# A change to a kernel

A Trainium2 kernel in raw Bass. Each change is traced through the code before it is run; then its result is given, and at the end why.

## The inputs

From the reference program:

~~~python
D_MODEL = 1024
BATCH = 1
SEQ = 512
DEPTH = 2
N_A_LAYERS = DEPTH // 2
N_B_LAYERS = DEPTH - N_A_LAYERS
Q_BLOCK = 128
NEG_INF = -1e30
NORM_EPS = 1e-6
NSA_HEADS = 16
NSA_GROUPS = 4
NSA_HPG = NSA_HEADS // NSA_GROUPS
NSA_DH = 64
CMP_BLOCK = 32
CMP_STRIDE = 16
CMP_HIDDEN = 256
SLC_BLOCK = 64
SLC_TOP = 16
WINDOW = 512
FORCE_SCORE = 1e4
NSA_IN_WIDTH = NSA_HEADS * NSA_DH + 6 * NSA_GROUPS * NSA_DH + 3 * NSA_HEADS
MLA_HEADS = 8
QK_NOPE = 128
QK_ROPE = 64
MLA_V = 128
Q_LORA = 384
KV_LORA = 256
ROPE_THETA = 10000.0
FFN_HIDDEN = -(-8 * D_MODEL // (3 * 256)) * 256
_gather_bg = jax.vmap(jax.vmap(lambda src, idx: src[idx]))
N_MIXERS = 2
N_GDN_LAYERS = (DEPTH + N_MIXERS - 1) // N_MIXERS
N_GLA_LAYERS = DEPTH // N_MIXERS
CHUNK = 64
CONV_K = 4
GDN_HEADS = 8
GDN_DK = 128
GDN_DV = 256
GDN_KEY = GDN_HEADS * GDN_DK
GDN_VAL = GDN_HEADS * GDN_DV
GDN_QKV = 2 * GDN_KEY + GDN_VAL
GDN_IN = GDN_QKV + GDN_VAL + 2 * GDN_HEADS
GLA_HEADS = 4
GLA_DK = 128
GLA_DV = 256
def setup_inputs(seed=0):
    out = dict(first_inputs(seed))
    for name, value in second_inputs(seed + 1).items():
        if name != "x":
            out[name + "_2"] = value
    return out
def setup_inputs(seed=0):
    import zlib
    import numpy as np
    out = dict(_drawn_inputs(seed))
    spreads = {}
    factors = {'a_attn_norm': 3.999,
     'a_q_norm': 8.0,
     'a_kcmp_norm': 8.0,
     'a_kslc_norm': 8.0,
     'a_kwin_norm': 8.0,
     'a_cmp_pos_k': 8.0,
     'a_cmp_pos_v': 5.612,
     'a_cmp_k_b1': 8.0,
     'a_cmp_v_b1': 8.0,
     'kv_norm': 8.0,
     'kv_c_norm': 8.0,
     'kv_k_norm': 8.0,
     'b_attn_norm': 8.0,
     'b_q_a_norm': 8.0,
     'b_q_norm': 8.0,
     'gdn_norm_w_2': 8.0,
     'gla_b_gk_2': 6.682,
     'gla_norm_w_2': 8.0}
    for name, (base, spread) in spreads.items():
        noise = np.random.default_rng([zlib.crc32(name.encode()), seed]).standard_normal(out[name].shape)
        drawn = base * np.exp(spread * noise) if base else spread * noise
        out[name] = jnp.asarray(drawn.astype(out[name].dtype))
    for name, factor in factors.items():
        out[name] = (out[name] * factor).astype(out[name].dtype)
    return out
~~~

## The kernel

This version passes the check below. Parts that the changes do not touch are left out, as marked.

~~~python
from contextlib import ExitStack
import numpy as np
import concourse.bass as bass
from concourse import mybir
P = 128
F32, F32R = mybir.dt.float32, mybir.dt.float32r
ALU = mybir.AluOpType
ACT = mybir.ActivationFunctionType
AX_X = mybir.AxisListType.X
T = 512
D = 1024
TT = T // P
DC = D // P
# ... lines 14 to 23 left out
FFN = 2816
FC = FFN // P
GDN_HEADS, GDN_DK, GDN_DV = 8, 128, 256
# ... lines 27 to 29 left out
TILES = 16
PANEL = TILES * P
SLOTS = 4
# ... lines 33 to 61 left out
class Panels:
    def __init__(self):
        self.done = [0] * SLOTS
    def passed(self, slots, trips=1):
        for s in slots:
            self.done[s] += trips
# ... lines 68 to 71 left out
def build_in(nc, io, ctx):
    def sb(name, *shape):
        return ctx.enter_context(nc.sbuf_tensor(name + "_sb", [P, *shape], F32))
    def sb_parts(name, *shape):
        with nc.sbuf_tensor(name + "_sb", [P, *shape], F32) as plain:
            pass
        return plain, ctx.enter_context(nc.sbuf_tensor(name + "_parts", [P, *shape], F32R))
    half = [""]
    sems = {}
    def S(name):
        if name not in sems:
            sems[name] = nc.alloc_semaphore(name + half[0])
        return sems[name]
    xT = sb("xT", DC, T)
    hT, h_hi = sb_parts("hT", DC, T)
    ring, lo_ring = zip(*[sb_parts(f"panel{s}", TILES, P) for s in range(SLOTS)])
# ... lines 88 to 94 left out
    with nc.sbuf_tensor("arena_sb", [P, ARENA], F32) as arena:
        pass
    hi_ring = [ctx.enter_context(nc.sbuf_tensor(f"panel{s}_upper", [P, TILES, P], F32R)) for s in range(SLOTS)]
    h_lo = ctx.enter_context(nc.sbuf_tensor("h_lower", [P, DC, T], F32R))
    with nc.sbuf_tensor("late_sb", [P, ARENA - AFTER_SPLIT], F32) as late_plain:
# ... lines 100 to 130 left out
    landed = [nc.alloc_semaphore(f"panel{s}_landed") for s in range(SLOTS)]
    used = [nc.alloc_semaphore(f"panel{s}_used") for s in range(SLOTS)]
    split = [nc.alloc_semaphore(f"panel{s}_split") for s in range(SLOTS)]
    sp_panels, pe_panels, pe_splits, act_panels, dve_panels = [Panels() for _ in range(5)]
    def load_panel(sp, slot, src, tiles, i=0):
        sp.wait_ge(used[slot], sp_panels.done[slot] + i + 1)
        sp.dma_start(ring[slot][:, 0:tiles, :], src).then_inc(landed[slot], 16)
    def panel_ready(pe, slot, i=0):
        pe.wait_ge(landed[slot], (i + pe_panels.done[slot] + 1) * 16)
        return ring[slot]
    def panel_done(eng, panels, slot, i=0):
        eng.wait_ge(used[slot], panels.done[slot] + i + 2)
# ... lines 143 to 148 left out
    def low(out, src, hi, engine=nc.vector):
        return engine.tensor_tensor(out, src, hi.bitcast(F32), ALU.subtract)
# ... lines 151 to 155 left out
    def split_panel(dve, link, slot, i=0):
        dve.wait_ge(landed[slot], (i + dve_panels.done[slot] + 1) * 16)
        link(high(hi_ring[slot][:, :, :], ring[slot][:, :, :]))
        low(lo_ring[slot][:, :, :], ring[slot][:, :, :], hi_ring[slot][:, :, :]).then_inc(split[slot], 1)
    def split_ready(pe, slot, i=0):
        pe.wait_ge(split[slot], i + pe_splits.done[slot] + 1)
        return hi_ring[slot], lo_ring[slot]
    def spread4(m, n=TT):
        return m.rearrange("p (a b) -> p a b", a=1).broadcast_to([P, n, P])
    def token_sums(out, squares):
        for t in range(TT):
            for e, sq in enumerate(squares):
# ... lines 168 to 232 left out
    TURN_AT = {name: w for w, (name, _, _) in enumerate(TURNS)}
    def turn_bank(name):
        return TURNS[TURN_AT[name]][2]
    def read_count(w):
        return sum(engine == TURNS[w][1] for _, engine, _ in TURNS[:w + 1])
# ... lines 238 to 242 left out
        before = [u for u in range(w) if TURNS[u][2] == TURNS[w][2]]
# ... lines 244 to 248 left out
    STAGED_AT = {name: n for n, name in enumerate(STAGED)}
# ... lines 250 to 287 left out
    def ops_before(v):
        return sum(2 * len(STEP_PIECES[u % PAIR_STEPS]) for u in range(v))
# ... lines 290 to 295 left out
    def sp_nsa(sp):
        first = flat2(ring[0][:, :, :])
        def piece(n):
            cols = slice(n * 2 * KV_COLS, (n + 1) * 2 * KV_COLS)
            sp.dma_start(first[:, cols], io["nsa_w"][0, :, cols]).then_inc(landed[0] if n == 3 else S(f"n_piece{n}_landed"), 16)
# ... lines 301 to 327 left out
    def pe_nsa(pe):
        def parts_of(p):
            slot = nsa_slot(p)[0]
            return flat2(hi_ring[slot][:, :, :]), flat2(lo_ring[slot][:, :, :])
# ... lines 332 to 342 left out
        def unit(p, hb):
            slot, i = nsa_slot(p)
            if hb == 0:
                pe.wait_ge(split[slot], pe_splits.done[slot] + sum(q % SLOTS == slot and not N_W1 <= q < N_Q1 for q in range(1, p + 1)))
# ... lines 347 to 551 left out
        def out(n, chunks):
            slot = nsa_slot(N_OUT + n // 2)[0]
            for k in chunks:
                last = mm3(ps[:, n, :], (hi_ring[slot][:, n % 2 * DC + k, :], lo_ring[slot][:, n % 2 * DC + k, :]), (h_hi[:, k, :], h_lo[:, k, :]),
# ... lines 556 to 559 left out
        for q in range(4):
            p = N_OUT + q
            slot = nsa_slot(p)[0]
            pe.wait_ge(split[slot], pe_splits.done[slot] + sum(o % SLOTS == slot and not N_W1 <= o < N_Q1 for o in range(1, p + 1)))
# ... lines 564 to 577 left out
    def act_nsa(act):
# ... lines 579 to 582 left out
        def upper(p):
            slot, i = nsa_slot(p)
            act.wait_ge(landed[slot], (act_panels.done[slot] + i + 1) * 16)
            nc.scalar.copy(hi_ring[slot][:, :, :], ring[slot][:, :, :]).then_inc(S("n_upper"), 1)
        def stage(p, t):
            await_unit(act, act_panels, p, t // 2)
# ... lines 589 to 593 left out
        def square(p, hb):
            await_unit(act, act_panels, p, hb)
# ... lines 596 to 609 left out
        def save_values(p, t):
            await_unit(act, act_panels, p, t // 2)
# ... lines 612 to 614 left out
        def gelu(n):
            slot, i = nsa_slot(N_W1 + n // 2 * 2 + 1)
            panel_done(act, act_panels, slot, i)
# ... lines 618 to 628 left out
        def save_pc(g):
            await_turned(act, ("pc", g))
            nc.scalar.copy(pcT[:, g, :], ps[:, turn_bank(("pc", g)), :]).then_inc(S("n_read_a"), 1)
# ... lines 632 to 635 left out
        nc.scalar.copy(flat2(gate_hi[:, :, :]), gate_w).then_inc(S("n_gate_upper"), 1)
# ... lines 637 to 639 left out
        nc.scalar.copy(gate_rows, ps[0:3 * HEADS, turn_bank("gate_rows"), :]).then_inc(S("n_read_a"), 1)
# ... lines 641 to 712 left out
        def turned(v):
# ... lines 714 to 716 left out
            nc.scalar.copy(pT[v % 2][:, :, :], ps[:, 4:6, :]).then_inc(S("n_pT"), 1)
        def upper_o(pair):
            act.wait_ge(S("n_valued"), (pair + 1) * PAIR_STEPS)
            nc.scalar.copy(h_hi[:, pair, :], ps[:, 6 + pair % 2, :]).then_inc(S("n_o_upper"), 1)
# ... lines 721 to 744 left out
        nsa_passed(act_panels)
    def dve_nsa(dve, link):
        first, first_hi, first_lo = [flat2(r[0][:, :, :]) for r in (ring, hi_ring, lo_ring)]
        for k in range(DC):
            if k % 2 == 0:
                n = k // 2
                cols = slice(n * 2 * KV_COLS, (n + 1) * 2 * KV_COLS)
                if n == 3:
                    dve.wait_ge(landed[0], 16)
# ... lines 754 to 756 left out
                low(first_lo[:, cols], first[:, cols], first_hi[:, cols]).then_inc(S("n_piece_split"), 1)
# ... lines 758 to 762 left out
        def lower(p):
            slot, i = nsa_slot(p)
            dve.wait_ge(S("n_upper"), uppers.index(p) + 1)
            low(lo_ring[slot][:, :, :], ring[slot][:, :, :], hi_ring[slot][:, :, :]).then_inc(split[slot], 1)
        dve.wait_ge(S("n_gate_upper"), 1)
        low(flat2(gate_lo[:, :, :]), gate_w, flat2(gate_hi[:, :, :])).then_inc(S("n_gate_split"), 1)
# ... lines 769 to 824 left out
        def normed(p):
# ... lines 826 to 871 left out
        normed(N_KW)
# ... lines 873 to 875 left out
        normed(N_Q0)
# ... lines 877 to 899 left out
        normed(N_Q[1])
# ... lines 901 to 909 left out
        normed(N_Q[2])
# ... lines 911 to 947 left out
        def lower_out(n):
# ... lines 949 to 951 left out
            low(lo_ring[slot][:, rows, :], ring[slot][:, rows, :], hi_ring[slot][:, rows, :]).then_inc(split[slot] if n % 4 == 3 else S("n_out_lower"), 1)
        def lower_o(pair):
            dve.wait_ge(S("n_o_upper"), pair + 1)
            low(h_lo[:, pair, :], ps[:, 6 + pair % 2, :], h_hi[:, pair, :]).then_inc(S("n_o_split"), 1)
# ... lines 956 to 995 left out
    def pool_nsa(pool):
        def lower(p):
            slot, i = nsa_slot(p)
            wait_apart(pool, "n_upper", uppers.index(p) + 1)
            low(lo_ring[slot][:, :, :], ring[slot][:, :, :], hi_ring[slot][:, :, :], nc.gpsimd).then_inc(split[slot], 1)
# ... lines 1001 to 1005 left out
    KQ, HT = DC // 2, T // 2
    BLOCK_COLS = KQ * P
    X11, X21, X22, U1, T2, T3, T4 = range(7)
    def wide(pair):
        return [flat2(part[:, :, :]) for part in pair]
    def piece(pair, n):
        return [part[:, n * KQ * HT:(n + 1) * KQ * HT].rearrange("p (k t) -> p k t", k=KQ) for part in pair]
# ... lines 1013 to 1016 left out
    ahead6 = take(6 * KQ * HT, parts=True)
    fresh(AFTER_SPLIT)
    all14 = take(14 * KQ * HT, parts=True)
# ... lines 1020 to 1027 left out
    ffn_act = {f: [six[:, n, :] for n in range(6)] + later for f, later in ffn_act.items()}
    low_of = {"ffn0": {X11: (ahead6, 0), U1: (ahead6, 1), X21: (ahead6, 2), X22: (ahead6, 3), T2: (upper_half, 0), T3: (upper_half, 1), T4: (upper_half, 2)},
              "ffn1": {X11: (all14, 8), U1: (all14, 9), X21: (all14, 10), X22: (all14, 11), T2: (all14, 0), T3: (all14, 1), T4: (all14, 2)}}
    high_of = {"ffn0": {X11: (ahead6, 4), X21: (ahead6, 5), X22: (lower_half, 0), U1: (lower_half, 1), T2: (lower_half, 2), T3: (lower_half, 3), T4: (upper_half, 3)},
               "ffn1": {X11: (all14, 12), X21: (all14, 13), X22: (all14, 3), U1: (all14, 4), T2: (all14, 5), T3: (all14, 6), T4: (all14, 7)}}
    x_plain = {f: [piece(*low_of[f][x])[0] for x in range(7)] for f in low_of}
    x_low = {f: [piece(*low_of[f][x])[1] for x in range(7)] for f in low_of}
    x_high = {f: [piece(*high_of[f][x])[1] for x in range(7)] for f in high_of}
    x_by_halves = {"ffn0": (ahead6[0], 0), "ffn1": (all14[0], 8)}
    def act_parts(f, n):
        hi, lo = [flat2(part[f][(X11, X21)[n // 2]]) for part in (x_high, x_low)]
# ... lines 1039 to 1043 left out
    FFN_DOWN = FC // 2
    PLAIN_PANELS = 3
# ... lines 1046 to 1050 left out
    def gu_slot(f, b):
        return GU_SLOTS[f][b % 3]
    def gu_count(f, slot):
        return sum(gu_slot(f, b) == slot for b in range(FC))
    def down_slot(f, p):
        return DOWN_SLOTS[f][p % SLOTS]
    def down_nth(f, p):
        return gu_count(f, down_slot(f, p)) + p // SLOTS
    def ffn_passed(f, *counts):
        for panels in counts:
            for b in range(FC):
                panels.passed([gu_slot(f, b)])
            for p in range(FFN_DOWN):
                panels.passed([down_slot(f, p)])
    def ffn_split(f, p):
        return sum(gu_slot(f, b) == down_slot(f, p) for b in range(PLAIN_PANELS)) + p // SLOTS
    def nth(b):
        return b - PLAIN_PANELS + 1
    SUM_ORDER = ("s1", "s3", "s2", "s4")
    def summed(name, b):
        return (b - PLAIN_PANELS) * len(SUM_ORDER) + SUM_ORDER.index(name) + 1
    HIGH_ORDER = ("m11", "m12", "m22", "s1", "s3", "s2", "s4")
# ... lines 1073 to 1096 stand in the diff
        return n + (FFN_DONE[name] if f == "ffn1" else 0)
    X_HIGH_ORDER = (X11, X21, X22, U1, T3, T2, T4)
    X_LOW_ORDER = (X11, X21, U1, T2, T3, X22, T4)
    def block_of(ring_part, slot, n):
        return flat2(ring_part[slot][:, :, :])[:, n * BLOCK_COLS:(n + 1) * BLOCK_COLS]
    def weights(f, name, b):
        slot = gu_slot(f, b)
        if name in ("m11", "m12", "s3", "m22"):
            n = ("m11", "m12", "s3", "m22").index(name)
            return [block_of(r, slot, n) for r in (ring, lo_ring, hi_ring)]
        n = ("s1", "s2", "s4").index(name)
        if (b - PLAIN_PANELS) % 2 == 0:
            return [block_of(r, SUMS_SLOT, n) for r in (ring, lo_ring, hi_ring)]
        if n == 0:
            return [block_of(r, SUMS_SLOT, 3) for r in (ring, lo_ring, hi_ring)]
        return late_sums[0][:, n - 1, :], late_sums[1][:, n - 1, :], late_sums[1][:, n + 1, :]
    def sp_ffn(sp, f):
        src = io[f"{f}_gate_up_w"]
        for b in range(FC):
            slot, i = gu_slot(f, b), b // 3
            if b < PLAIN_PANELS:
                load_panel(sp, slot, src[b, :, :], TILES, i)
                continue
            whole = flat2(ring[slot][:, :, :])
            if b < 2 * PLAIN_PANELS:
                sp.wait_ge(used[slot], sp_panels.done[slot] + i + 1)
# ... lines 1123 to 1125 left out
            sp.wait_ge(used[slot], sp_panels.done[slot] + i + 1)
            sp.dma_start(whole[:, 2 * BLOCK_COLS:], src[b, :, 2 * BLOCK_COLS:]).then_inc(landed[slot], 16)
# ... lines 1128 to 1132 left out
    def bottom_landed(eng, panels, f, b):
        slot = gu_slot(f, b)
        eng.wait_ge(landed[slot], (panels.done[slot] + b // 3 + 1) * 16)
# ... lines 1136 to 1142 left out
    def dve_ffn_start(dve, link, f, gain, out_ready):
        x_hi, x_lo = ffn_x[f]
        for n in range(DC + 1):
# ... lines 1146 to 1158 left out
            if n == 4:
                dve.wait_ge(S("ffn_x_added"), after(f, "x_added", 4))
                dve.sem_inc(S("ffn_pair_free"))
                dve.sem_inc(S("ffn_pair_free"))
            if n == 6:
                dve.wait_ge(S("ffn_x_added"), after(f, "x_added", 6))
                dve.sem_inc(S("ffn_pair_free"))
            if n in (3, 5):
                split_panel(dve, link, gu_slot(f, n // 4), 0)
    def pe_ffn(pe, f):
        x_hi, x_lo = ffn_x[f]
        def plain(b):
            slot = gu_slot(f, b)
            w_hi, w_lo = split_ready(pe, slot, b // 3)
            pe.wait_ge(S("ffn_pair_free"), after(f, "pair_free", b + 1))
            for up in range(2):
                for k in range(DC):
# ... lines 1176 to 1178 left out
                    if b == 0 and not up and k == KQ:
# ... lines 1180 to 1183 left out
        def product(b, name, x, bank, begins):
            _, w_lo, w_hi = weights(f, name, b)
            pe.wait_ge(S("ffn_low"), after(f, "low", LOW_AT[name, b]))
            if b == PLAIN_PANELS:
                pe.wait_ge(S("ffn_x_low"), after(f, "x_low", X_LOW_ORDER.index(x) + 1))
            for k in range(KQ):
                rows = slice(k * P, (k + 1) * P)
                last = mm3(ps[:, bank, 0:HT], (w_hi[:, rows], w_lo[:, rows]), (x_high[f][x][:, k, :], x_low[f][x][:, k, :]), begins and k == 0, k == KQ - 1,
                           skip_group_check=not begins)
            return last
        def first(b):
            pe.wait_ge(S("ffn_pair_free"), after(f, "pair_free", b + 1))
            product(b, "m11", X11, GU_BANKS[b % 3][0], True)
        def second(b):
            if nth(b) > 1:
                pe.wait_ge(S("ffn_moved_out"), after(f, "moved_out", OUT_AT["y", b - 1]))
            product(b, "m12", X21, Y_BANK, True).then_inc(S("ffn_product"), 1)
        def fifth(b):
            product(b, "s1", U1, GU_BANKS[b % 3][1], True).then_inc(S("ffn_product"), 1)
        def sixth(b):
            pe.wait_ge(S("ffn_combined"), after(f, "combined", COMBINED_AT["c11", b]))
            product(b, "s2", T2, GU_BANKS[b % 3][0], False).then_inc(S("ffn_product"), 1)
        def seventh(b):
            pe.wait_ge(S("ffn_moved_out"), after(f, "moved_out", OUT_AT["u2", b]))
            product(b, "s3", T3, GU_BANKS[b % 3][0], False).then_inc(S("ffn_product"), 1)
        def third(b):
            pe.wait_ge(S("ffn_moved_out"), after(f, "moved_out", OUT_AT["p5", b]))
            product(b, "s4", X22, GU_BANKS[b % 3][1], False).then_inc(S("ffn_product"), 1)
        def fourth(b):
            pe.wait_ge(S("ffn_combined"), after(f, "combined", COMBINED_AT["c22", b]))
            product(b, "m22", T4, GU_BANKS[b % 3][0], False).then_inc(used[gu_slot(f, b)], 1)
        def down_product(p, kk, n):
# ... lines 1216 to 1218 left out
            return mm3(ps[:, n, :], (hi_ring[slot][:, kk * DC + n, :], lo_ring[slot][:, kk * DC + n, :]), parts, p == 0 and kk == 0, end and kk == 1)
# ... lines 1220 to 1224 left out
        def down(p):
            slot = down_slot(f, p)
            split_ready(pe, slot, ffn_split(f, p))
            if p == FFN_DOWN - 1:
                pe.wait_ge(S("ffn_act_split"), after(f, "act_split", FC))
# ... lines 1230 to 1238 left out
        for b in range(PLAIN_PANELS):
            plain(b)
        first(PLAIN_PANELS)
        second(PLAIN_PANELS)
        fifth(PLAIN_PANELS)
        for b in range(PLAIN_PANELS, FC - 1):
# ... lines 1245 to 1248 left out
            third(b)
            fifth(b + 1)
            fourth(b)
        b = FC - 1
        sixth(b)
        pe.wait_ge(S("ffn_pair_free"), after(f, "pair_free", PLAIN_PANELS + FC - 2))
        down_first(SUM_BANK, 2)
        seventh(b)
        third(b)
# ... lines 1258 to 1260 left out
        pe.wait_ge(S("ffn_pair_free"), after(f, "pair_free", PLAIN_PANELS + FC - 1))
        down_first(4, 5)
        pe.wait_ge(S("ffn_act_split"), after(f, "act_split", 2))
        for n in range(2, DC):
            down_product(0, 1, n)
        pe.wait_ge(S("ffn_pair_free"), after(f, "pair_free", PLAIN_PANELS + FC))
        for kk in range(2):
            for n in range(2):
                last = down_product(0, kk, n)
        last.then_inc(used[down_slot(f, 0)], 1)
        for p in range(1, FFN_DOWN):
            down(p)
        ffn_passed(f, pe_panels)
        for b in range(PLAIN_PANELS):
            pe_splits.passed([gu_slot(f, b)])
        for p in range(FFN_DOWN):
            pe_splits.passed([down_slot(f, p)])
# ... lines 1278 to 1284 stand in the diff
        def raise_w(b, *names):
            for name in names:
                if name in ("m11", "m12"):
                    top_landed(act, f, b)
                elif name == "m22":
                    bottom_landed(act, act_panels, f, b)
                else:
                    act.wait_ge(S("ffn_sum"), after(f, "sum", summed(name, b)))
                plain, _, hi = weights(f, name, b)
                nc.scalar.copy(hi, plain).then_inc(S("ffn_high"), 1)
        def silu(b):
            if b < PLAIN_PANELS:
                act.wait_ge(S("ffn_scaled"), after(f, "scaled", b + 1))
            else:
                act.wait_ge(S("ffn_combined"), after(f, "combined", COMBINED_AT["c12", b]))
            nc.scalar.activation(ffn_silu[b % 2], ffn_silu[b % 2], ACT.Silu).then_inc(S("ffn_silu"), 1)
        def u2_out(b):
            act.wait_ge(S("ffn_product"), after(f, "product", PRODUCT_AT["p6", b]))
            nc.scalar.copy(ffn_u2, ps[:, GU_BANKS[b % 3][0], 0:HT]).then_inc(S("ffn_moved_out"), 1)
        def y_out(b):
            act.wait_ge(S("ffn_product"), after(f, "product", PRODUCT_AT["p2", b]))
            if nth(b) > 1:
                act.wait_ge(S("ffn_combined"), after(f, "combined", COMBINED_AT["c11", b - 1]))
            nc.scalar.copy(ffn_y, ps[:, Y_BANK, 0:HT]).then_inc(S("ffn_moved_out"), 1)
        def p5_out(b):
            act.wait_ge(S("ffn_product"), after(f, "product", PRODUCT_AT["p5", b]))
            if nth(b) > 1:
                act.wait_ge(S("ffn_combined"), after(f, "combined", COMBINED_AT["c22", b - 1]))
# ... lines 1313 to 1318 stand in the diff
        raise_w(b, "m11", "m12", "m22")
        silu(0)
        for x in (U1, T3, T2, T4):
            raise_x(x)
        raise_w(b, "s1", "s3", "s2", "s4")
        silu(1)
        raise_w(b + 1, "m11", "m12")
        y_out(b)
        raise_w(b + 1, "m22", "s1", "s3", "s2")
        silu(2)
        raise_w(b + 1, "s4")
        p5_out(b)
        for b in range(PLAIN_PANELS, FC):
            u2_out(b)
            if b + 2 < FC:
                raise_w(b + 2, "m11", "m12")
            if b + 1 < FC:
                y_out(b + 1)
            if b + 2 < FC:
                raise_w(b + 2, "m22", "s1", "s3", "s2")
            silu(b)
            if b + 2 < FC:
                raise_w(b + 2, "s4")
            if b + 1 < FC:
                p5_out(b + 1)
        ffn_passed(f, act_panels)
    def dve_ffn(dve, link, f, ahead=False):
# ... lines 1346 to 1352 left out
        def norm(c):
            whole, at = x_by_halves[f]
            by_piece = whole[:, at * KQ * HT:(at + 4) * KQ * HT].rearrange("p (a k t) -> p a k t", a=4, k=KQ)
            out = by_piece[:, 0:2, c, :] if c < KQ else by_piece[:, 2:4, c - KQ, :]
            nc.vector.scalar_tensor_tensor(out, halves(xT[:, c, :]), V(("ffn_norm0", "ffn_norm1")[f == "ffn1"], c), halves(var[:]), ALU.mult, ALU.mult)\
                .then_inc(S("ffn_normed"), 1)
        def x_sum(out, a, b, op, earlier):
            if earlier:
                dve.wait_ge(S("ffn_x_summed"), after(f, "x_summed", earlier))
            nc.vector.tensor_tensor(flat2(x_plain[f][out]), flat2(a), flat2(b), op).then_inc(S("ffn_x_summed"), 1)
        def lower_x(*pieces):
            for x in pieces:
                dve.wait_ge(S("ffn_x_high"), after(f, "x_high", X_HIGH_ORDER.index(x) + 1))
                out, plain, hi = [flat2(part[f][x]) for part in (x_low, x_plain, x_high)]
                if x == T2:
                    last = nc.vector.scalar_tensor_tensor(out, plain, -1.0, hi.bitcast(F32), ALU.mult, ALU.subtract)
                else:
# ... lines 1370 to 1375 stand in the diff
            dve.wait_ge(S("ffn_silu"), after(f, "silu", b + 1))
            link(nc.vector.tensor_tensor(ffn_silu[b % 2], ffn_silu[b % 2], var[:], ALU.mult))
            panel_done(dve, dve_panels, gu_slot(f, b), b // 3)
            nc.vector.scalar_tensor_tensor(ffn_act[f][b], ps[:, GU_BANKS[b][1], :], -1.0, ffn_silu[b % 2], ALU.mult, ALU.mult).then_inc(S("ffn_pair_free"), 1)
        def add_w(b, *names):
            plain = {name: weights(f, name, b)[0] for name in HIGH_ORDER}
            m21 = plain["s3"]
            for name in names:
                if name == "s1":
                    top_landed(dve, f, b)
                    bottom_landed(dve, dve_panels, f, b)
                    if b == PLAIN_PANELS:
                        dve.wait_ge(used[SUMS_SLOT], dve_panels.done[SUMS_SLOT] + 1)
                    if nth(b) > 2:
                        dve.wait_ge(S("ffn_product"), after(f, "product", PRODUCT_AT["p5", b - 2]))
                    last = nc.vector.tensor_tensor(plain["s1"], m21, plain["m22"], ALU.add)
                elif name == "s3":
                    last = nc.vector.tensor_tensor(plain["s3"], m21, plain["m11"], ALU.add)
                elif name == "s2":
                    if nth(b) > 2:
                        dve.wait_ge(S("ffn_product"), after(f, "product", PRODUCT_AT["p6", b - 2]))
                    dve.wait_ge(S("ffn_sum"), after(f, "sum", summed("s1", b)))
                    last = nc.vector.tensor_tensor(plain["s2"], plain["s1"], plain["m11"], ALU.add)
                else:
                    if nth(b) > 2:
                        dve.wait_ge(S("ffn_product"), after(f, "product", PRODUCT_AT["p3", b - 2]))
                    dve.wait_ge(S("ffn_sum"), after(f, "sum", summed("s2", b)))
                    last = nc.vector.tensor_tensor(plain["s4"], plain["s2"], plain["m12"], ALU.add)
                last.then_inc(S("ffn_sum"), 1)
        def lower_w(b, *names):
            for name in names:
                plain, lo, hi = weights(f, name, b)
                dve.wait_ge(S("ffn_high"), after(f, "high", raised(name, b)))
                low(lo, plain, hi).then_inc(S("ffn_low"), 1)
        def c11(b):
            dve.wait_ge(S("ffn_pair_free"), after(f, "pair_free", PLAIN_PANELS + b - 1))
            dve.wait_ge(S("ffn_moved_out"), after(f, "moved_out", OUT_AT["y", b]))
            nc.vector.tensor_tensor(ffn_silu[b % 2][:, 0:HT], ps[:, GU_BANKS[b % 3][0], 0:HT], ffn_y, ALU.add).then_inc(S("ffn_combined"), 1)
        def c22(b):
            dve.wait_ge(S("ffn_pair_free"), after(f, "pair_free", PLAIN_PANELS + b))
            dve.wait_ge(S("ffn_moved_out"), after(f, "moved_out", OUT_AT["p5", b]))
            dve.wait_ge(S("ffn_product"), after(f, "product", PRODUCT_AT["p7", b]))
            nc.vector.tensor_tensor(ffn_c22, ps[:, GU_BANKS[b % 3][0], 0:HT], ffn_p5, ALU.add).then_inc(S("ffn_combined"), 1)
        def c12(b):
            dve.wait_ge(S("ffn_moved_out"), after(f, "moved_out", OUT_AT["u2", b]))
            dve.wait_ge(S("ffn_product"), after(f, "product", PRODUCT_AT["p3", b]))
            nc.vector.tensor_tensor(ffn_silu[b % 2][:, HT:T], ps[:, GU_BANKS[b % 3][1], 0:HT], ffn_u2, ALU.add).then_inc(S("ffn_combined"), 1)
        def acts(b):
            dve.wait_ge(S("ffn_silu"), after(f, "silu", b + 1))
            dve.wait_ge(S("ffn_combined"), after(f, "combined", COMBINED_AT["c22", b]))
            nc.vector.tensor_tensor(ffn_act[f][b][:, HT:T], ffn_silu[b % 2][:, HT:T], ffn_c22, ALU.mult)
            panel_done(dve, dve_panels, gu_slot(f, b), b // 3)
            nc.vector.tensor_tensor(ffn_act[f][b][:, 0:HT], ps[:, GU_BANKS[b % 3][0], 0:HT], ffn_silu[b % 2][:, 0:HT], ALU.mult).then_inc(S("ffn_pair_free"), 1)
        def split_down(p):
            split_panel(dve, link, down_slot(f, p), down_nth(f, p))
        def split_acts(p, *kks):
            if p >= 2:
                panel_done(dve, dve_panels, down_slot(f, p - 2), down_nth(f, p - 2))
            for kk in kks:
                last = high(act_parts(f, p % 2 * 2 + kk)[0], ffn_act[f][2 * p + kk])
            link(last)
# ... lines 1437 to 1444 stand in the diff
        gate_scaled(0)
        dve.wait_ge(S("ffn_normed"), after(f, "normed", DC))
# ... lines 1447 to 1484 stand in the diff
            if b + 2 < FC:
                add_w(b + 2, "s4")
                lower_w(b + 2, "m12")
            if b == FC - 2:
                first_hi_part, first_lo_part = first_parts(f)
                link(high(first_hi_part, ffn_act[f][0]))
                low(first_lo_part, ffn_act[f][0], first_hi_part).then_inc(S("ffn_act_split"), 1)
                split_down(0)
                split_acts(0, 1)
        acts(FC - 1)
        split_down(1)
        for p in range(FFN_DOWN):
            if p + 1 < FFN_DOWN:
                split_acts(p + 1, 0, 1)
            if p + 2 < FFN_DOWN:
                split_down(p + 2)
            elif p + 2 == FFN_DOWN and ahead:
                split_panel(dve, link, 1, sum(down_slot(f, q) == 1 for q in range(FFN_DOWN)))
# ... lines 1503 to 1570 left out
    def unit_ready(eng, panels, n):
# ... lines 1572 to 1576 left out
        eng.wait_ge(S("m_unit"), n + 1 - sum(end < n for end in LAST_OF.values()))
# ... lines 1578 to 1592 left out
    def sp_mla(sp):
        def load(p, src):
            slot, i = mla_slot(p)
            sp.wait_ge(used[slot], sp_panels.done[slot] + i + 1)
            sp.dma_start(flat2(ring[slot][:, :, :])[:, 0:mla_cols(p)], src[:, 0:mla_cols(p)]).then_inc(landed[slot], 16)
# ... lines 1598 to 1605 left out
    def pe_mla(pe):
        def parts_of(p):
            slot = mla_slot(p)[0]
            return flat2(hi_ring[slot][:, :, :]), flat2(lo_ring[slot][:, :, :])
        def latent(k):
# ... lines 1611 to 1616 left out
            for t in range(TT):
                if k == 0:
                    pe.wait_ge(S("ffn_added"), after("ffn0", "added", 2 * t + 2))
                for part, (c, n) in enumerate(((0, LQ), (LQ, LKV))):
# ... lines 1621 to 1756 left out
        def out(n, heads):
            slot, i = mla_slot(P_OUT + n // 2)
            for h in heads:
                last = mm3(ps[:, n, :], (hi_ring[slot][:, n % 2 * DC + h, :], lo_ring[slot][:, n % 2 * DC + h, :]), mla_o(h), h == 0, h == MH - 1)
# ... lines 1761 to 1777 left out
    def act_mla(act):
        def upper(p):
            slot, i = mla_slot(p)
            act.wait_ge(landed[slot], (act_panels.done[slot] + i + 1) * 16)
            hi, w = flat2(hi_ring[slot][:, :, :]), flat2(ring[slot][:, :, :])
# ... lines 1783 to 1785 left out
        def upper_x(c):
            act.wait_ge(S("ffn_added"), after("ffn0", "added", c + 1))
            nc.scalar.copy(h_hi[:, c, :], xT[:, c, :]).then_inc(S("m_x_upper"), 1)
# ... lines 1789 to 1798 left out
        for t in range(TT):
            act.wait_ge(S("m_zq"), t + 1)
            nc.scalar.copy(zst[:, t, 0:LQ], ps[:, 2 * t, 0:LQ]).then_inc(S("m_zq_out"), 1)
        for t in range(TT):
            act.wait_ge(S("m_kv_turned"), t + 1)
            nc.scalar.copy(h_hi[:, QLC:QLC + KVC, tokens(t)], ps[:, 2 * t + 1, 0:KV_LORA].rearrange("p (c n) -> p c n", c=KVC)).then_inc(S("m_kv_upper"), 1)
        def upper_q(t):
            act.wait_ge(S("m_q_turned"), t + 1)
            nc.scalar.copy(h_hi[:, 0:QLC, tokens(t)], ps[:, 2 * t, 0:LQ].rearrange("p (c n) -> p c n", c=QLC)).then_inc(S("m_q_upper"), 1)
# ... lines 1808 to 1813 left out
        def square(n, e):
            unit_ready(act, act_panels, n)
# ... lines 1816 to 1823 left out
        def save(m):
# ... lines 1825 to 1829 left out
            else:
                last = nc.scalar.copy((kTr, qTr)[b - 2][:, :, tokens(t)], src)
# ... lines 1832 to 1840 left out
        for n in range(V_FIRST, QR_FIRST):
# ... lines 1842 to 1844 left out
            unit_ready(act, act_panels, n)
# ... lines 1846 to 1860 left out
        for n in range(Q_FIRST, UNITS_M):
# ... lines 1862 to 1864 left out
            nc.scalar.copy(staging[m % 4], ps[:, 2 * (n % TT) + 1, :]).then_inc(S("m_q_out"), 1)
# ... lines 1866 to 1878 left out
        def turned(v):
# ... lines 1880 to 1883 left out
            nc.scalar.copy(mpT[v % 2][:, :, 0:n], ps[:, 4:6, 0:n]).then_inc(S("m_pT"), 1)
        def upper_o(v):
            pair, t, n = m_step(v)
            act.wait_ge(S("m_valued"), v + 1)
            nc.scalar.copy(o_parts(pair)[0][:, :, tokens(t)], ps[:, 6 + v % 2, 0:SPAN].rearrange("p (h n) -> p h n", h=2)).then_inc(S("m_o_upper"), 1)
        def upper_out(n):
            slot, i = mla_slot(P_OUT + n // 4)
            if n % 4 == 0:
                act.wait_ge(landed[slot], (act_panels.done[slot] + i + 1) * 16)
            rows = slice(n % 4 * 4, n % 4 * 4 + 4)
            nc.scalar.copy(hi_ring[slot][:, rows, :], ring[slot][:, rows, :]).then_inc(S("m_out_upper"), 1)
# ... lines 1895 to 1903 left out
        mla_passed(act_panels)
# ... lines 1905 to 1908 left out
    def dve_mla_tail(dve, link):
        def lower(p):
            slot, i = mla_slot(p)
            dve.wait_ge(S("m_upper"), p + 1)
            hi, lo, w = [flat2(r[slot][:, :, :]) for r in (hi_ring, lo_ring, ring)]
            for cols, gain in mla_pieces(p):
                last = nc.vector.scalar_tensor_tensor(lo[:, cols], w[:, cols], gain, hi[:, cols].bitcast(F32), ALU.mult, ALU.subtract)
            last.then_inc(split[slot], 1)
        def lower_x(c):
            dve.wait_ge(S("m_x_upper"), c + 1)
            low(h_lo[:, c, :], xT[:, c, :], h_hi[:, c, :]).then_inc(S("m_x_split"), 1)
        return lower, lower_x
    def dve_mla(dve, link, lower):
# ... lines 1922 to 1939 left out
        for t in range(TT):
            dve.wait_ge(S("m_kv_upper"), t + 1)
            low(h_lo[:, QLC:QLC + KVC, tokens(t)], ps[:, 2 * t + 1, 0:KV_LORA].rearrange("p (c n) -> p c n", c=KVC), h_hi[:, QLC:QLC + KVC, tokens(t)])\
                .then_inc(S("m_kv_split"), 1)
        def lower_q(t):
            dve.wait_ge(S("m_q_upper"), t + 1)
            low(h_lo[:, 0:QLC, tokens(t)], ps[:, 2 * t, 0:LQ].rearrange("p (c n) -> p c n", c=QLC), h_hi[:, 0:QLC, tokens(t)]).then_inc(S("m_q_split"), 1)
# ... lines 1947 to 2069 left out
        def lower_o(v):
# ... lines 2071 to 2073 left out
            low(lo[:, :, tokens(t)], ps[:, 6 + v % 2, 0:SPAN].rearrange("p (h n) -> p h n", h=2), hi[:, :, tokens(t)]).then_inc(S("m_o_split"), 1)
        def lower_out(n):
# ... lines 2076 to 2078 left out
            low(lo_ring[slot][:, rows, :], ring[slot][:, rows, :], hi_ring[slot][:, rows, :]).then_inc(split[slot] if n % 4 == 3 else S("m_out_lower"), 1)
# ... lines 2080 to 2179 left out
    def act_gdn_early(act):
        for c in range(DC):
            act.wait_ge(S("ffn_added"), after("ffn1", "added", c + 1))
            nc.scalar.copy(h_hi[:, c, :], xT[:, c, :]).then_inc(S("g_x_upper"), 1)
    def dve_gdn_early(dve):
        for c in range(DC + 1):
            if c < DC:
                dve_ffn_add(dve, "ffn1", c)
            if c:
                dve.wait_ge(S("g_x_upper"), c)
                low(h_lo[:, c - 1, :], xT[:, c - 1, :], h_hi[:, c - 1, :]).then_inc(S("ffn_x_split"), 1)
# ... lines 2191 to 2204 left out
    def pe_gdn(pe):
# ... lines 2206 to 2217 left out
        def project(h, c, k0, k1, first=False, gated=False):
# ... lines 2219 to 2226 left out
            w_hi, w_lo = split_ready(pe, slot, h) if k0 == 0 and c % 2 == 0 else (hi_ring[slot], lo_ring[slot])
# ... lines 2228 to 2232 left out
        def project_gate(h, t, k0=0, k1=DC):
# ... lines 2234 to 2238 left out
            w_hi, w_lo = [w[:, :, :].rearrange("p (k c) n -> p k (c n)", k=DC) for w in (hi_ring[3], lo_ring[3])]
# ... lines 2240 to 2252 left out
        def output_side(n, a):
            cols = slice(a * 2 * P, (a + 1) * 2 * P)
            w_hi, w_lo = split_ready(pe, GOUT, GH - 1) if n == 0 and a == 0 else (hi_ring[GOUT], lo_ring[GOUT])
# ... lines 2256 to 2265 left out
        def output(p, n0, n1):
            w_hi, w_lo = split_ready(pe, GOUT, p) if n0 == 0 else (hi_ring[GOUT], lo_ring[GOUT])
# ... lines 2268 to 2410 left out
        project(0, 1, 0, DC, first=True)
        beta_alpha()
        project(0, 2, 0, DC, first=True)
        qk_sums(0)
        cumulate()
        project(0, 3, 0, DC, first=True)
# ... lines 2417 to 2429 left out
    def act_gdn(act):
# ... lines 2431 to 2433 left out
        def gate(h, pair):
            if pair:
                panel_done(act, act_panels, 3, h)
# ... lines 2437 to 2439 left out
        def upper(slot, h):
            act.wait_ge(landed[slot], (h + act_panels.done[slot] + 1) * 16)
            nc.scalar.copy(flat2(hi_ring[slot][:, :, :]), flat2(ring[slot][:, :, :])).then_inc(S(f"g_high{slot}"), 1)
# ... lines 2443 to 2458 left out
        def chain(i, h, first=False):
# ... lines 2460 to 2474 left out
            for l in range(2, LEVELS):
                r = halves[0] if l == LEVELS - 1 else slice(0, P)
                act.wait_ge(S("g_xt"), i * (LEVELS - 2) + l - 1)
                nc.scalar.copy(Xh[r, :, :], ps[r, 3, 0:TT * HALF].rearrange("p (t c) -> p t c", t=TT)).then_inc(S("g_x"), 1)
# ... lines 2479 to 2490 left out
            else:
                act.wait_ge(landed[GOUT], (i + act_panels.done[GOUT] + 1) * 16)
# ... lines 2493 to 2512 left out
            if h is None:
# ... lines 2514 to 2517 left out
                act.wait_ge(landed[1], (act_panels.done[1] + GH + 1) * 16)
                nc.scalar.copy(flat2(hi_ring[1][:, :, :]), flat2(ring[1][:, :, :])).then_inc(S("l_first_upper"), 1)
# ... lines 2520 to 2547 left out
        act_panels.passed(range(SLOTS), GH)
    def dve_gdn(dve, link):
        def lower(slot, h):
            dve.wait_ge(S(f"g_high{slot}"), h + (slot == GOUT))
            low(lo_ring[slot][:, :, :], ring[slot][:, :, :], hi_ring[slot][:, :, :]).then_inc(split[slot], 1)
        def lower_out_quarter(n):
            dve.wait_ge(S("g_out_upper"), n // 2 + 1)
            dve_out_lower(slice(n * 4, n * 4 + 4), n // 2, GOUT).then_inc(split[GOUT] if n == 3 else S("g_out_lower"), 1)
# ... lines 2556 to 2732 left out
        split_panel(dve, link, 2, 0)
        link(nc.vector.memset(U[second, :, first], 0.0))
        conv_taps(0)
        split_panel(dve, link, 3, 0)
# ... lines 2737 to 2806 left out
    def act_out_means(act, slot):
        for e in range(2):
            rows = slice(e * DC, (e + 1) * DC)
            nc.scalar.activation(hi_ring[slot][:, rows, :], ring[slot][:, rows, :], ACT.Copy, scale=-1.0 / D, accum_out=ln_out_mean[:, e:e + 1]).then_inc(S("ln_out_mean"), 1)
    def act_out_upper(act, j, slot, done):
        for e in range(2):
            rows = slice(e * DC, (e + 1) * DC)
            act.wait_ge(S("ln_out_mean"), j * 2 + e + 1)
            nc.scalar.activation(hi_ring[slot][:, rows, :], ring[slot][:, rows, :], ACT.Identity, bias=ln_out_mean[:, e:e + 1]).then_inc(S(done), 1)
    def dve_out_lower(rows, e, slot):
        return nc.vector.scalar_tensor_tensor(lo_ring[slot][:, rows, :], ring[slot][:, rows, :], ln_out_mean[:, e:e + 1], hi_ring[slot][:, rows, :].bitcast(F32), ALU.add, ALU.subtract)
# ... lines 2818 to 2834 left out
    def dve_ln(dve, link, j, gain, bias=None, parts=None, halves_of=None, meanwhile=None):
# ... lines 2836 to 2844 left out
        low(column_lo, ln_std, column_hi).then_inc(S("ln_columns"), 1)
# ... lines 2846 to 3108 left out
    def act_gla(act):
# ... lines 3110 to 3114 left out
        def save_k(h):
            panel_done(act, act_panels, 1, h)
            nc.scalar.copy(l_kn, ps[:, PROJ_BANK + 1, :]).then_inc(S("l_qk"), 1)
        def upper(slot, h):
            act.wait_ge(landed[slot], (h + act_panels.done[slot] + 1) * 16)
            nc.scalar.copy(flat2(hi_ring[slot][:, :, :]), flat2(ring[slot][:, :, :])).then_inc(S(f"l_high{slot}"), 1)
# ... lines 3121 to 3128 left out
        def save_v(h, pair):
# ... lines 3130 to 3133 left out
            nc.scalar.copy(l_v[:, 2 * pair:2 * pair + 2, :], ps[:, PROJ_BANK + pair, :].rearrange("p (t e) -> p t e", t=2)).then_inc(S("l_v"), 1)
# ... lines 3135 to 3151 left out
        def chain(i, h):
            first = i == 0
            for l in range(2, LEVELS):
# ... lines 3155 to 3173 left out
                elif h is None and l == 2:
                    act.wait_ge(landed[1], (act_panels.done[1] + LH + 1) * 16)
# ... lines 3176 to 3190 left out
            nc.scalar.copy(l_A[halves[0], :, halves[1]], ps[halves[0], 3, 0:TT * HALF].rearrange("p (t c) -> p t c", t=TT)).then_inc(S("l_cross"), 1)
# ... lines 3192 to 3194 left out
            nc.scalar.copy(l_kdT[:, :, :], ps[:, 7, :].rearrange("p (t d) -> p t d", t=TT)).then_inc(S("l_kdT"), 1)
# ... lines 3196 to 3229 left out
        nc.scalar.copy(lowT_hi[0:GLA_RANK, :], ps[0:GLA_RANK, 7, :]).then_inc(S("l_lowT"), 1)
# ... lines 3231 to 3240 left out
    def dve_gla_first(dve, c):
        dve.wait_ge(S("l_first_upper"), 1)
        rows = slice(c * DC, (c + 1) * DC)
        low(lo_ring[1][:, rows, :], ring[1][:, rows, :], hi_ring[1][:, rows, :]).then_inc(split[1] if c else S("l_first_lower"), 1)
    def dve_gla_low(dve, link):
        dve.wait_ge(S("gla_const_landed"), 32)
        link(high(low_hi[:, :, :], low_w[:, :, :]))
        low(low_lo[:, :, :], low_w[:, :, :], low_hi[:, :, :]).then_inc(S("l_low_split"), 1)
    def dve_gla(dve, link):
# ... lines 3250 to 3252 left out
        low(up_lo[r, :], up_w[r, :], up_hi[r, :]).then_inc(S("l_low_split"), 1)
        link(nc.vector.memset(l_A[halves[1], :, halves[0]], 0.0))
        dve.wait_ge(S("l_lowT"), 1)
        low(lowT_lo[r, :], ps[r, 7, :], lowT_hi[r, :]).then_inc(S("l_low_split"), 1)
# ... lines 3257 to 3292 left out
        def lower(slot, h):
            dve.wait_ge(S(f"l_high{slot}"), h + (slot == OUT))
            low(lo_ring[slot][:, :, :], ring[slot][:, :, :], hi_ring[slot][:, :, :]).then_inc(split[slot], 1)
        def chain(i, p, h):
            def fill(l):
                if h is None:
                    add(p, l)
                    dve_ln_total(dve, 1, l, "l_added", (LH - 2) * DC)
                    if l in (4, 5):
                        e = l - 4
                        dve.wait_ge(S("l_out_upper"), e + 1)
                        dve_out_lower(slice(e * DC, (e + 1) * DC), e, 1).then_inc(split[1] if e else S("l_out_lower"), 1)
# ... lines 3305 to 3431 left out
    with nc.Block() as block:
# ... lines 3433 to 3451 left out
        def _(dve):
# ... lines 3453 to 3457 left out
            lower, lower_x = dve_mla_tail(dve, link)
# ... lines 3459 to 3530 left out
def constants():
# ... lines 3532 to 3550 left out
    before = p[:, None] <= p[None, :]
    levels, pairs = [], []
    for l in range(7):
        b = 1 << l
        low = (p[:, None] // (2 * b) == p[None, :] // (2 * b)) & (p[:, None] // b % 2 == 1) & (p[None, :] // b % 2 == 0)
# ... lines 3556 to 3564 left out
def pack(a):
# ... lines 3566 to 3601 left out
    for h in range(GDN_HEADS):
        key, v, gate = h * P, 2048 + h * GDN_DV, 4096 + h * GDN_DV
# ... lines 3604 to 3651 left out
~~~

## The check

Each version is built for the chip and then run in the instruction-level simulator with its race detector on. The run must end, and the outputs must be finite and agree with the reference within bounds. A version can fail by a data race, a semaphore race, a deadlock, NaN or inf, wrong values, a read of memory that it has not written, or a refusal by the build. The simulator fills memory that was never written with NaN and refuses most reads of bytes that still belong to an earlier tile.

## Change 1, to the kernel above

~~~diff
--- before.py
+++ after.py
@@ -1073,24 +1073,25 @@
     def raised(name, b):
         return (b - PLAIN_PANELS) * len(HIGH_ORDER) + HIGH_ORDER.index(name) + 1
     EARLY_LOWS, LATE_LOWS = ("m11", "s1", "m12"), ("s2", "s3", "s4", "m22")
-    LOW_AT = {}
-    for panel in range(PLAIN_PANELS, FC + 1):
-        if panel > PLAIN_PANELS:
-            for name in LATE_LOWS:
-                LOW_AT[name, panel - 1] = len(LOW_AT) + 1
-        if panel < FC:
+    FIRST_LOWS = [(name, PLAIN_PANELS + later) for name, later in
+                  (("m11", 0), ("m12", 0), ("s1", 0), ("s2", 0), ("m11", 1), ("s3", 0), ("s4", 0), ("m12", 1), ("s1", 1), ("m22", 0))]
+    LOW_AT = {key: n + 1 for n, key in enumerate(FIRST_LOWS)}
+    for panel in range(PLAIN_PANELS + 1, FC):
+        for name in LATE_LOWS:
+            LOW_AT[name, panel] = len(LOW_AT) + 1
+        if panel + 1 < FC:
             for name in EARLY_LOWS:
-                LOW_AT[name, panel] = len(LOW_AT) + 1
+                LOW_AT[name, panel + 1] = len(LOW_AT) + 1
     PRODUCT_AT, OUT_AT, COMBINED_AT = {}, {}, {}
     for panel in range(PLAIN_PANELS - 1, FC):
         for table, names in [(PRODUCT_AT, (("p6", 0), ("p2", 1), ("p7", 0), ("p3", 0), ("p5", 1))), (OUT_AT, (("u2", 0), ("y", 1), ("p5", 1))),
-                             (COMBINED_AT, (("c11", 1), ("c22", 0), ("c12", 0)))]:
+                             (COMBINED_AT, (("c22", 0), ("c11", 1), ("c12", 0)))]:
             for name, ahead in names:
                 if PLAIN_PANELS <= panel + ahead < FC:
                     table[name, panel + ahead] = len(table) + 1
     FFN_DONE = {"x_added": DC, "x_upper": DC, "squared": DC, "squares_added": DC - 1, "x_split": DC, "var": 1, "std": 1, "summed": 1, "scaled": PLAIN_PANELS,
                 "silu": FC, "gate": PLAIN_PANELS, "pair_free": PLAIN_PANELS + FC, "act_split": FC, "down": DC - 1, "added": DC,
-                "normed": DC, "x_summed": 4, "x_high": 7, "x_low": 7, "sum": (FC - PLAIN_PANELS) * len(SUM_ORDER),
+                "third_high": 1, "normed": DC, "x_summed": 4, "x_high": 7, "x_low": 7, "sum": (FC - PLAIN_PANELS) * len(SUM_ORDER),
                 "high": (FC - PLAIN_PANELS) * len(HIGH_ORDER), "low": len(LOW_AT), "product": len(PRODUCT_AT), "moved_out": len(OUT_AT), "combined": len(COMBINED_AT)}
     FFN_DONE.update({f"top{n}": 16 * sum(b % 3 == n for b in range(PLAIN_PANELS, FC)) for n in range(3)})
     def after(f, name, n):
@@ -1278,7 +1279,7 @@
     def act_ffn(act, f):
         def raise_x(x):
             if x in (X11, X21, X22):
-                act.wait_ge(S("ffn_normed"), after(f, "normed", DC))
+                act.wait_ge(S("ffn_normed"), after(f, "normed", KQ if x == X11 else DC))
             else:
                 act.wait_ge(S("ffn_x_summed"), after(f, "x_summed", (T3, U1, T2, T4).index(x) + 1))
             nc.scalar.activation(x_high[f][x], x_plain[f][x], ACT.Copy, scale=-1.0 if x == T2 else 1.0).then_inc(S("ffn_x_high"), 1)
@@ -1313,6 +1314,9 @@
             nc.scalar.copy(ffn_p5, ps[:, GU_BANKS[b % 3][1], 0:HT]).then_inc(S("ffn_moved_out"), 1)
         act.wait_ge(S("ffn_var"), after(f, "var", 1))
         nc.scalar.activation(var[:], var[:], ACT.Sqrt).then_inc(S("ffn_std"), 1)
+        third = gu_slot(f, 2)
+        act.wait_ge(landed[third], (act_panels.done[third] + 1) * 16)
+        nc.scalar.copy(hi_ring[third][:, :, :], ring[third][:, :, :]).then_inc(S("ffn_third_high"), 1)
         b = PLAIN_PANELS
         for x in (X11, X21, X22):
             raise_x(x)
@@ -1370,6 +1374,8 @@
                     last = low(out, plain, hi)
                 last.then_inc(S("ffn_x_low"), 1)
         def gate_scaled(b):
+            if b >= 2:
+                dve.wait_ge(S("ffn_pair_free"), after(f, "pair_free", PLAIN_PANELS + b - 1))
             dve.wait_ge(S("ffn_gate"), after(f, "gate", b + 1))
             nc.vector.tensor_tensor(ffn_silu[b % 2], ps[:, GU_BANKS[b][0], :], var[:], ALU.mult).then_inc(S("ffn_scaled"), 1)
         def plain_act(b):
@@ -1437,8 +1443,11 @@
             for kk in kks:
                 hi, lo = act_parts(f, p % 2 * 2 + kk)
                 low(lo, ffn_act[f][2 * p + kk], hi).then_inc(S("ffn_act_split"), 1)
+        def lower_third():
+            third = gu_slot(f, 2)
+            dve.wait_ge(S("ffn_third_high"), after(f, "third_high", 1))
+            low(lo_ring[third][:, :, :], ring[third][:, :, :], hi_ring[third][:, :, :]).then_inc(split[third], 1)
         b = PLAIN_PANELS
-        split_panel(dve, link, gu_slot(f, 2), 0)
         scale()
         for c in range(DC):
             norm(c)
@@ -1447,38 +1456,50 @@
         xs = x_plain[f]
         x_sum(T3, xs[X22], xs[U1], ALU.subtract, 0)
         x_sum(U1, xs[X11], xs[U1], ALU.subtract, 0)
-        plain_act(0)
+        lower_third()
         x_sum(T2, xs[X22], xs[U1], ALU.add, 2)
         add_w(b, "s1", "s3")
         x_sum(T4, xs[T2], xs[X21], ALU.subtract, 3)
-        add_w(b, "s2")
-        lower_x(X11, X21)
-        add_w(b, "s4")
+        add_w(b, "s2", "s4")
         gate_scaled(1)
-        lower_w(b, *EARLY_LOWS)
+        lower_x(X11)
+        lower_w(b, "m11")
+        plain_act(0)
+        lower_x(X21)
+        lower_w(b, "m12")
+        lower_x(U1)
+        lower_w(b, "s1")
+        lower_x(T2)
+        lower_w(b, "s2")
+        gate_scaled(2)
         plain_act(1)
-        lower_x(U1, T2)
-        lower_w(b, *LATE_LOWS)
-        gate_scaled(2)
-        lower_x(T3, X22)
-        add_w(b + 1, "s1", "s3")
+        add_w(b + 1, "s1")
+        lower_w(b + 1, "m11")
+        lower_x(T3)
+        lower_w(b, "s3")
+        lower_x(X22)
+        c11(b)
+        lower_w(b, "s4")
+        lower_w(b + 1, "m12")
+        add_w(b + 1, "s3", "s2")
+        lower_w(b + 1, "s1")
         lower_x(T4)
-        add_w(b + 1, "s2")
-        c11(b)
+        lower_w(b, "m22")
+        add_w(b + 1, "s4")
         plain_act(2)
-        lower_w(b + 1, "m11", "s1")
-        add_w(b + 1, "s4")
-        lower_w(b + 1, "m12")
         for b in range(PLAIN_PANELS, FC):
+            if b == PLAIN_PANELS:
+                c22(b)
             if b + 1 < FC:
                 lower_w(b + 1, *LATE_LOWS)
             if b > PLAIN_PANELS:
                 acts(b - 1)
             if b + 2 < FC:
                 add_w(b + 2, "s1", "s3", "s2")
+            if b > PLAIN_PANELS:
+                c22(b)
             if b + 1 < FC:
                 c11(b + 1)
-            c22(b)
             if b + 2 < FC:
                 lower_w(b + 2, "m11", "s1")
             c12(b)
~~~

### Trace

1. The diff, hunk by hunk.
- Table hunk: `LOW_AT` starts from the ten entries of `FIRST_LOWS`, `COMBINED_AT` puts c22 before c11, and `FFN_DONE` gains `third_high`.
- `raise_x`: X11 waits for `normed` 4 instead of 8.
- `act_ffn`: a ScalarE copy of the third panel from `ring` to `hi_ring`, incrementing `ffn_third_high`.
- `gate_scaled`: for b >= 2, a wait on `ffn_pair_free`.
- `dve_ffn`: `lower_third` replaces `split_panel`. The prologue is reordered over panels 3 and 4, and c22 moves ahead of c11.
- Memory touched includes `ring`/`lo_ring`/`hi_ring`, `ffn_silu`, `ffn_c22`, the GU banks and the x pieces.

2. Does `LOW_AT` match the vector queue? The lowers are issued as m11(3), m12(3), s1(3), s2(3), m11(4), s3(3), s4(3), m12(4), s1(4), m22(3). These are the ten entries 1..10 in order. Loop trip b=3 then lowers s2, s3, s4, m22 of 4, followed by m11, s1, m12 of 5, which the table numbers 11..17. A middle panel repeats this. The last table trip, panel 21, adds only four late names, giving 10 + 17*7 + 4 = 133 = 19*7. The numbering agrees.

3. Does `COMBINED_AT` match? Panel 2 gives c11(3)=1. Panel 3 gives c22(3)=2, c11(4)=3, c12(3)=4, and panel 4 gives c22(4)=5, c11(5)=6, c12(4)=7. The queue runs c11(3), c22(3), c11(4), c12(3), acts(3), c22(4), c11(5), c12(4). At b=21 only c22 and c12 remain, as in the table. The counts hold.

4. Third panel. ScalarE waits `landed[third]` at (done+1)*16, copies to the F32R upper part and increments. VectorE waits `third_high` 1 (2 for ffn1), subtracts in place and increments `split[third]` once. `plain(2)` waits for done+1 of that semaphore. Before `lower_third`, VectorE needs only the waits of `scale()`, gate 1, from `plain(0)`, and the norms. The ScalarE copy needs the landing and the standard deviation. No cycle forms. Operands are SBUF fp32, legal on both engines.

5. X11 at normed 4. `norm(c)` with c < 4 writes pieces 0 and 1, which are X11 and U1's starting data. X11 is therefore complete after four increments. The later overwrite of X11 by `lower_x(X11)` waits `x_high` 1 and follows every x_sum that reads it. The x lowers run X11, X21, U1, T2, T3, X22, T4, exactly `X_LOW_ORDER`.

6. `ffn_silu`. `gate_scaled(2)` writes buffer 0 and waits `pair_free` 3+2-1 = 4, which `plain_act(0)` gives (3 from the start, then one). `plain_act(0)` is ahead of it in the queue, so the wait is met. `c11(3)` waits for 5, given by `plain_act(1)`, also ahead. `c22(3)` waits for 6, given by `plain_act(2)`. `c22(4)` waits for 7, from `acts(3)` just before it, which also reads the old `ffn_c22` first.

7. Could the moved c22 block? `c22(3)` needs p7(3), hence c11(3), `u2_out(3)` and low s3(3)=6, all available, and the copy p5(3), which follows raise s4(4). The s4 add of panel 4 precedes it on VectorE. The exact PE order in the left-out lines 1245 to 1248 is not visible, but low entries 1..10 are already issued by then. No printed wait closes a cycle.

8. Block 3 weights. Does an in-place lower destroy a source still needed? `sb_parts` closes the plain F32 tensor before allocating the F32R one, so `ring[s]` and `lo_ring[s]` are the same bytes. `weights` returns `block_of(ring)` and `block_of(lo_ring)` at the same n, so `lower_w` overwrites the plain block. For b=3, `add_w(b, "s1", "s3")` and `add_w(b, "s2", "s4")` both precede `lower_w(b, "m11")`. Panel 3 keeps its sources.

9. Block 4 under the same question. The new order is `add_w(b + 1, "s1")`, `lower_w(b + 1, "m11")`, then T3, s3(3), X22, c11(3), s4(3), m12(4), and only then `add_w(b + 1, "s3", "s2")`. The s3 sum is `tensor_tensor(plain["s3"], m21, plain["m11"], ALU.add)`, and s2 adds `plain["m11"]` too. By that point m11(4) holds m11 minus its upper part, a small remainder. s3(4) becomes about m21 and s2(4) about s1. In addition `lower_w(b + 1, "m12")` precedes `add_w(b + 1, "s4")`, which reads `plain["m12"]`, so s4(4) is damaged as well. The steady loop lowers m11 after s1, s3, s2, and m12 after s4, so only panel 4 is hit, in both FFNs.

10. Is the misplaced read at least ordered after the lower's write? The lower of m11(4) increments `ffn_low` to 5. The s3 branch has no wait at all. Between the two, VectorE waits on `x_high`, `ffn_high` 6, 7 and 9, `pair_free` 5 and `moved_out` y(3). ScalarE never waits on `ffn_low` in the printed lines. y(3) comes through p2(3), for which PE waited only `ffn_low` 2, and `pair_free` 5 was given by `plain_act(1)`, earlier than the lower. Nothing carries `ffn_low` 5 back to VectorE.

11. Does a same-engine read after write need one? The Trainium skill's VectorE page says the DRAIN does not make a same-engine read-after-write safe, although its measurement finds one intervening op removes the staleness. The kernel waits even across intervening ops: s2 waits `ffn_sum` for s1 with s3 between, T4 waits `x_summed` 3 with two adds between, and other pairs use `link`. That fits a detector wanting a semaphore for each such dependency. The m11(4) pair has none; for m12(4) into s4(4), the `ffn_sum` wait for s2(4) does follow the m12 lower. That wait may cover m12 by queue order, but nothing similar covers m11.

12. Weighing. The m11(4) overwrite before its sums is certain on every schedule. The same pair is a read after write on VectorE with no semaphore between, met in the middle of ffn0 before any output is compared. The forecast is therefore a data race report on the m11 block of panel 4.

Verdict before the run: it fails with a data race (chance of passing: 3 in 100).

### Result

The version failed with a data race.

~~~text
RaceCondition: Single-core race (core 0)
READ(panel0_sb) without proper synchronization with prior op WRITE(panel0_parts) which is DVE instruction #686, but this READ is only synchronized with DVE instructions through #684.
Prior Instruction I-3341 : DVE TensorTensor wait:S[ffn_high]>=8 out=[dt.float32r@panel0_parts_set:[[2048, 128], [1, 512]]] in=[dt.float32@panel0_sb_set:[[2048, 128], [1, 512]], dt.float32@panel0_upper_set:[[2048, 128], [1, 512]]] op=AluOpType.subtract  update:S[ffn_low]++1
Current Instruction I-3355 : DVE TensorTensor out=[dt.float32@panel0_sb_set+1024:[[2048, 128], [1, 512]]] in=[dt.float32@panel0_sb_set+1024:[[2048, 128], [1, 512]], dt.float32@panel0_sb_set:[[2048, 128], [1, 512]]] op=AluOpType.add  update:S[ffn_sum]++1
~~~

## Trying a fix

Steps 9 and 10 found it: I-3341, waiting `ffn_high` 8, lowers m11(4) at `panel0_parts`; I-3355 is the s3(4) sum, at +1024, reading that block as `panel0_sb`. Every panel 4 sum must precede the lower of its source; s4 before m12 needs the same cure.

~~~diff
--- before.py
+++ after.py
@@ -1474,5 +1474,5 @@
         gate_scaled(2)
         plain_act(1)
-        add_w(b + 1, "s1")
+        add_w(b + 1, "s1", "s3", "s2")
         lower_w(b + 1, "m11")
         lower_x(T3)
@@ -1481,10 +1481,9 @@
         c11(b)
         lower_w(b, "s4")
+        add_w(b + 1, "s4")
         lower_w(b + 1, "m12")
-        add_w(b + 1, "s3", "s2")
         lower_w(b + 1, "s1")
         lower_x(T4)
         lower_w(b, "m22")
-        add_w(b + 1, "s4")
         plain_act(2)
         for b in range(PLAIN_PANELS, FC):
~~~

All four sums of panel 4 now read plain m11 and m12 before the lowers overwrite them, as in the loop. `SUM_ORDER` and the ten entries of `FIRST_LOWS` keep their order, so no count moves. The earlier s2 write follows `plain_act(1)`, whose `silu` 2 wait covers ScalarE as far as the kernel before the change did. The left-out PE order and the place of `late_sums` remain a risk, and the race may have hidden another fault; a pass is likely. Chance of passing: 82 in 100.

The patched version passed the check.

The check passes, with the order of `SUM_ORDER` and `FIRST_LOWS` kept; the patched version was not run on a chip. The patch cures the fault and gives up issuing the two lowers ahead of these sums. The s4 move was not tested alone. The forecast's "All four sums of panel 4 now read plain m11 and m12" is too wide: s3 and s2 read m11, s4 reads m12, and s1 reads m21 and m22.

## Why change 1 failed

The deciding rule is in the code: an in-place lower must follow every sum that reads its block. The semaphore missing between the lower and the later read is the message's rule. Before the change, s1, s3 and s2 of panel 4 preceded the m11 lower, and s4 preceded the m12 lower. A chip would be harmed too: with the lower finished, s3 and s2 would still be built from a remainder (not run).

The trace in hindsight. Steps 8 to 10 decided it: aliased storage, the m11 lower ahead of s3, and nothing carrying `ffn_low` 5 back to VectorE.

One number in step 10 is false: "`ffn_high` 6, 7 and 9". s3(3) is fifth in `HIGH_ORDER`, so the waits are 5, 7 and 9; the conclusion stands.

The result settles step 11's doubt for the m11 pair: the checker does not accept VectorE queue order there, with operations between. Whether s4's `ffn_sum` wait covers the m12 lower was not reached.

The second fault, m12(4) lowered before s4(4), is absent from the patched version. Step 7 rested partly on left-out PE lines.

To carry over. When a software pipeline is reordered around an in-place split whose plain and low parts share storage, list every later reader of each plain block and check that all are issued before its lower, that the lower is ordered after them (by a wait for those on another engine), and that any true read after the write has a semaphore wait or, on the same engine, an explicit drain.
